# A change to a kernel

A Trainium2 kernel in raw Bass. Each change is traced through the code before it is run; then its result is given, and at the end why.

## The inputs

From the reference program:

~~~python
D_MODEL = 1024
BATCH = 1
SEQ = 256
DEPTH = 2
CHUNK = 64
N_EVEN = (DEPTH + 1) // 2
N_ODD = DEPTH // 2
POOL_WINDOWS = (2, 4, 8, 16)
N_POOL_GROUPS = 4
POOL_WIDTH = D_MODEL // 2
POOL_GROUP = POOL_WIDTH // N_POOL_GROUPS
SB_HEAD_DIM = 64
SB_HEADS = (D_MODEL // 2) // SB_HEAD_DIM
SB_WIDTH = SB_HEADS * SB_HEAD_DIM
SB_BLOCK = 128
IN_WIDTH = POOL_WIDTH + 3 * SB_WIDTH
MIX_WIDTH = POOL_WIDTH + SB_WIDTH
RW_HEAD = 64
RW_HEADS = D_MODEL // RW_HEAD
W_LORA = 64
A_LORA = 64
G_LORA = 160
GN_EPS = 64e-5
N_EXPERTS = 64
TOP_K = 8
N_GROUPS = 8
TOPK_GROUPS = 4
EXPERT_FF = 256
SHARED_FF = 256
ROUTED_SCALE = 2.5
MOE_BLOCK = 128
DN_ALPHA = (2.0 * DEPTH) ** 0.25
DN_BETA = (8.0 * DEPTH) ** -0.25
LN_EPS = 1e-5
kernel_name = 'hybrid_pool_stickbreak_rwkv7_moe'
~~~

The reference program's inputs, by name, type and shape:

~~~text
x: float32 [1, 256, 1024]
ln_mix_g: float32 [2, 1024]
ln_mix_b: float32 [2, 1024]
ln_ffn_g: float32 [2, 1024]
ln_ffn_b: float32 [2, 1024]
ab_w_in: float32 [1, 1024, 2048]
ab_pool_w: float32 [1, 4, 128, 128]
ab_pool_scale: float32 [1, 512]
ab_w_out: float32 [1, 1024, 1024]
rw_mu: float32 [1, 6, 1024]
rw_w_r: float32 [1, 1024, 1024]
rw_w_k: float32 [1, 1024, 1024]
rw_w_v: float32 [1, 1024, 1024]
rw_w_w1: float32 [1, 1024, 64]
rw_w_w2: float32 [1, 64, 1024]
rw_w0: float32 [1, 1024]
rw_a1: float32 [1, 1024, 64]
rw_a2: float32 [1, 64, 1024]
rw_a0: float32 [1, 1024]
rw_g1: float32 [1, 1024, 160]
rw_g2: float32 [1, 160, 1024]
rw_k_k: float32 [1, 1024]
rw_k_a: float32 [1, 1024]
rw_r_k: float32 [1, 16, 64]
rw_lnx_g: float32 [1, 1024]
rw_lnx_b: float32 [1, 1024]
rw_w_o: float32 [1, 1024, 1024]
moe_w_router: float32 [2, 1024, 64]
moe_e_bias: float32 [2, 64]
moe_w_gate: float32 [2, 64, 1024, 256]
moe_w_up: float32 [2, 64, 1024, 256]
moe_w_down: float32 [2, 64, 256, 1024]
moe_ws_gate: float32 [2, 1024, 256]
moe_ws_up: float32 [2, 1024, 256]
moe_ws_down: float32 [2, 256, 1024]
~~~

## The kernel

This version passes the check below. Parts that the changes do not touch are left out, as marked.

~~~python
import math
from contextlib import ExitStack
import numpy as np
import concourse.bass as bass
from concourse import mybir
P = 128
D = 1024
T = 256
TT = T // P
KT = D // P
E = 64
FF = 256
FT = FF // P
NG = 8
GE = E // NG
TOPG = 4
B = 64
# ... lines 18 to 23 stand in the diff
NCH = T // CH
ALPHA = 4.0 ** 0.25
LN_EPS = 1e-5
# ... lines 27 to 36 left out
AX = mybir.AxisListType.X
ds = bass.ds
class Link:
# ... lines 40 to 44 left out
    def sync(self):
        self.eng.wait_ge(self.sem, self.base + self.n)
    def enter(self, i, first, per):
        self.start, self.per = self.base + self.n, per
        self.base, self.n = self.start + (i - first) * per, 0
    def leave(self, count):
        assert self.n == self.per, (self.n, self.per)
        self.base, self.n = self.start + count * self.per, 0
def program(nc, a):
    ctx = ExitStack()
    with ctx:
        def sb(name, shape, dt=F32):
            return ctx.enter_context(nc.sbuf_tensor(name, shape, dt))
        def sem(name):
            return ctx.enter_context(nc.semaphore(name))
        X = sb("X", [P, TT, D])
        xT = sb("xT", [P, KT, T])
        GB = sb("GB", [P, 2, D])
        RING = sb("RING", [P, 3, 6144])
# ... lines 64 to 69 stand in the diff
        iotab = sb("iotab", [P, B])
        tri8 = sb("tri8", [P, NG, NG])
        MK = sb("MK", [P, 2, P])
# ... lines 73 to 80 left out
        ecol = sb("ecol", [P, 1])
        ioi = sb("ioi", [P, T + 1], I32)
        elist = sb("elist", [1, NOV], I32)
# ... lines 84 to 90 stand in the diff
            def __init__(self, buf, at=0, end=None):
                self.buf, self.at, self.end = buf, at, end
            def __call__(self, *shape):
# ... lines 94 to 103 left out
        am = Area(AR, 0, AFL)
# ... lines 105 to 120 left out
        top8 = am(TT, 8)
        SEL = am(TT, E)
        gsum = am(TT)
# ... lines 124 to 144 stand in the diff
        ax = Area(AR, 0, AFL)
        WB = ax(2, 2048)
        mix0 = ax.at
        a0_ = Area(AR, mix0, AFL)
        CAT = a0_(KT, T)
        UQK = a0_(12, T)
# ... lines 151 to 169 left out
        AT = a1_(KT, T)
        SG = a1_(KT, T)
# ... lines 172 to 261 left out
        def layer_norm(v, link, st):
            v.wait_ge(s_gb, 32 * (st + 1))
            for t in range(TT):
# ... lines 265 to 275 left out
                nc.vector.tensor_scalar(mv[:, 3:4], mv[:, 1:2], LN_EPS, None, ALU.add).then_inc(s_var, 1)
# ... lines 277 to 282 left out
                nc.vector.scalar_tensor_tensor(out=X[:, t, :], in0=X[:, t, :], scalar=mv[:, 2:3], in1=GB[:, 1, :],
                                               op0=ALU.mult, op1=ALU.add).then_inc(s_ln, 1)
# ... lines 285 to 288 left out
        def load_ln(sp, st):
# ... lines 290 to 293 left out
            sp.dma_start(GB[:, 0, :], g[l:l + 1, :].to_broadcast([P, D])).then_inc(s_gb, 16)
            sp.dma_start(GB[:, 1, :], b[l:l + 1, :].to_broadcast([P, D])).then_inc(s_gb, 16)
        def chunk(i):
            return WB[:, i % 2, :].rearrange("p (k c) -> p k c", k=KT)
        def load_chunk(sp, src, b, c):
            sp.dma_start(chunk(b), src[:, :, ds(c * CB, CB)]).then_inc(s_wl[b], 16)
# ... lines 300 to 329 left out
        def out_project(pe, x, base, l, tile_ready):
# ... lines 331 to 344 left out
            pe.sem_inc(s_res, 1)
        def copy_tiles(s, dst, tile0, iters):
            with s.Fori(0, iters) as i:
                for n in range(4):
                    s.wait_ge(s_pj, 4 * i + (tile0 + n + 1))
                    nc.scalar.copy(dst[:, ds(4 * i + n, 1), :], PS[:, 4 + n:5 + n, 0:T]).then_inc(s_pe, 1)
        def constants(g):
# ... lines 352 to 360 left out
            g.sem_inc(s_const, 1)
# ... lines 362 to 384 left out
            for lv in range(6):
# ... lines 386 to 390 left out
                for pattern, base, mult in (([[-2 * w, nb], [0, w]], 0, 1), ([[2 * w, nb], [0, w]], w - 1, -1)):
                    keep(hi, pattern, base, mult, ALU.is_ge)
# ... lines 393 to 398 stand in the diff
            link(nc.gpsimd.tensor_scalar(thr[:, :], ioi[:, 1:NR + 1], float(B), None, ALU.mult))
            link(nc.gpsimd.tensor_scalar(rbase[:, :], ioi[:, 1:NR + 1], -float(B), 1.0, ALU.mult, ALU.add))
            link.sync()
            g.sem_inc(s_const, 1)
# ... lines 403 to 418 left out
        def sp_mix0(sp):
# ... lines 420 to 426 left out
            sp.dma_start(EB[:, :, :].rearrange("p l e -> p (l e)"),
                         a["moe_e_bias"].rearrange("(o l) e -> o (l e)", o=1).to_broadcast([P, 2 * E])).then_inc(s_vec, 16)
# ... lines 429 to 444 left out
        def gp_mix0(g):
# ... lines 446 to 448 left out
            src, w = UQK[:, 0:4, :], 1
            for lv, dst in enumerate([WS1, WS2, WS1, WS2]):
# ... lines 451 to 455 left out
                nc.gpsimd.tensor_tensor(DIF[:, lv, :], DIF[:, lv, :], UQK[:, lv, :], ALU.subtract).then_inc(s_dif, 1)
                src, w = dst, 2 * w
# ... lines 458 to 504 left out
        def act_mix0(s):
            s.sem_inc(s_pe, 4)
# ... lines 507 to 509 left out
            def turned(q):
# ... lines 511 to 521 left out
            for n in range(4):
                s.wait_ge(s_pj, 12 + n + 1)
                nc.scalar.copy(V0[:, n % 2, (n // 2) * CB:(n // 2) * CB + CB], PS[:, 4 + n, 0:CB]).then_inc(s_pe, 1)
# ... lines 525 to 537 left out
        def dve_mix0(v, link):
# ... lines 539 to 541 left out
            for q in range(TT):
# ... lines 543 to 545 left out
                for n in range(4):
                    nc.vector.scalar_tensor_tensor(
                        out=ZM[:, 2 * n:2 * n + 2, :], in0=PS[:, 4 * q + n, :].rearrange("p (h k) -> p h k", h=2),
                        scalar=HD ** -0.5, in1=MQ[:, q:q + 1, :].to_broadcast([P, 2, T]),
                        op0=ALU.mult, op1=ALU.add).then_inc(s_zm, 1)
# ... lines 551 to 577 left out
        def sp_mix1(sp):
# ... lines 579 to 582 left out
            for dst, src in [(w1, a["rw_w_w1"][0].rearrange("(p k) c -> p k c", k=KT)),
                             (a1w, a["rw_a1"][0].rearrange("(p k) c -> p k c", k=KT)),
                             (w2[0:64, :], a["rw_w_w2"][0]), (a2[0:64, :], a["rw_a2"][0])]:
                sp.dma_start(dst, src).then_inc(s_lw, 16)
# ... lines 587 to 590 left out
            for src, ready in ((wr, (TK + 6, TK + 8, TR + 2, TR + 4)), (wv, (TR + 6, TR + 8, TV + 2, TV + 4))):
                for c in range(4):
                    sp.wait_ge(s_pj, ready[c])
                    load_chunk(sp, src, c % 2, c)
                    if src is wr and c == 1:
                        for dst, s_ in [(g1, a["rw_g1"][0].rearrange("(p k) c -> p k c", k=KT)),
                                        (g2a, a["rw_g2"][0][0:P, :]), (g2b[0:32, :], a["rw_g2"][0][P:160, :])]:
                            sp.dma_start(dst, s_).then_inc(s_lw, 16)
# ... lines 599 to 731 left out
        both = list(enumerate(pairs))
        def at(i, z, count=1, n=0):
# ... lines 734 to 799 left out
        def act_mix1(s):
# ... lines 801 to 809 left out
            for m in range(2):
                dst = (SG, AT)[m]
# ... lines 812 to 879 left out
        def gp_mix1(g):
# ... lines 881 to 896 left out
            g.sem_inc(r["residual_terms_ready"], FREE)
# ... lines 898 to 900 left out
            with g.Fori(0, NPASS) as i:
# ... lines 902 to 916 left out
                for z, b in both:
                    n = P * (2 * i + z)
                    dst = V1[:, :, ds(n, P)]
# ... lines 920 to 927 left out
                for z, b in both:
                    n = P * (2 * i + z)
                    dst = V1[:, :, ds(n, P)]
                    G.tensor_tensor(dst, dst, LGB[:, 1:2, ds(n, P)].to_broadcast([P, TT, P]),
                                    ALU.add).then_inc(r["residual_terms_ready"], 1)
            link.leave(NPASS)
        def pe_mix1(pe):
# ... lines 935 to 986 left out
            pe.sem_inc(r["gram_k_done"], FREE)
            pe.sem_inc(r["y_done"], FREE)
# ... lines 989 to 992 left out
            pe.sem_inc(r["pairs_done"], 1)
# ... lines 994 to 1002 left out
        def pe_pass(pe, i):
            mm = nc.tensor.matmul
            for z, b in both:
# ... lines 1006 to 1010 left out
                ins.then_inc(r["turned"], 1)
            def grams(z, m, bank, sem_):
# ... lines 1013 to 1018 left out
                ins.then_inc(sem_, 1)
# ... lines 1020 to 1048 left out
            for c in range(NCH):
                t, p0 = c // 2, CH * (c % 2)
                rows = slice(p0, p0 + CH)
                for z, b in both:
# ... lines 1053 to 1061 left out
                    if c:
                        pe.wait_ge(r["state_ready"], at(i, z, NCH - 1, c - 1))
                        ins = mm(PS[rows, 4 * z, 0:P], b.KR[:, t, 0, rows], b.SS[:, c, :], start=False, stop=True,
                                 skip_group_check=True)
# ... lines 1066 to 1082 left out
            for z, b in both:
                for t in range(TT):
                    o = t * P
                    for c in range(2):
                        rows = slice(c * CH, (c + 1) * CH)
                        mm(PS[rows, 4 * z + 3, o:o + P], b.KR[:, t, 1, rows], b.SS[:, 2 * t + c, :], start=True, stop=False,
                           skip_group_check=True)
                    for h in range(2):
                        hc = slice(h * HD, h * HD + HD)
                        mm(PS[:, 4 * z + 3, o + h * HD:o + h * HD + HD], b.NQ[:, h, t, 1, :], b.VP[:, t, hc],
                           start=False, stop=False, skip_group_check=True)
                        ins = mm(PS[:, 4 * z + 3, o + h * HD:o + h * HD + HD], b.MP[:, h, t, 1, :], b.UU[:, t, hc],
# ... lines 1095 to 1109 stand in the diff
            past = {n: l * count for n, count in per_layer.items()}
            st = 2 * l + 1
            wg, wu, wd = a["moe_w_gate"][l], a["moe_w_up"][l], a["moe_w_down"][l]
# ... lines 1113 to 1117 left out
            def load_gate_up(sp, e, slot):
                g, u, d = wslot(slot)
                sp.dma_start(g, gate_src(wg, e)).then_inc(q["gu_w"][slot], 16)
                sp.dma_start(u, gate_src(wu, e)).then_inc(q["gu_w"][slot], 16)
            def load_down(sp, e, slot):
                sp.dma_start(wslot(slot)[2], down_src(wd, e)).then_inc(q["dn_w"][slot], 16)
# ... lines 1124 to 1126 left out
            def prefetch(sp):
# ... lines 1128 to 1130 left out
                sp.dma_start(g, a["moe_ws_gate"][l].rearrange("(p k) f -> p k f", k=KT)).then_inc(q["shared_loaded"], 16)
                sp.dma_start(u, a["moe_ws_up"][l].rearrange("(p k) f -> p k f", k=KT)).then_inc(q["shared_loaded"], 16)
                sp.dma_start(d, a["moe_ws_down"][l].rearrange("(k p) d -> p k d", p=P)).then_inc(q["shared_loaded"], 16)
                if l == 0:
                    load_expert(sp, 0, 0)
            def loads(sp):
# ... lines 1137 to 1139 left out
                with sp.Fori(1, PAIRS // 2) as i:
                    for half in range(2):
                        sp.wait_ge(q["gate_up_done"], 2 * i + (half - 1) + past["gate_up_done"])
                        for s in range(2):
                            load_gate_up(sp, 4 * i + 2 * half + s, 2 * half + s)
                        sp.wait_ge(q["down1"], 2 * i + (half - 1) + past["down1"])
# ... lines 1146 to 1149 left out
                with sp.If(most > B):
                    sp.wait_ge(q["over_list"], 1)
                    rounds = nc.sync.value_load(cnti[0:1, 2 * l + 1:2 * l + 2], min_val=1, max_val=NOV // 2)
                    with sp.Fori(0, rounds) as i:
                        sp.wait_ge(q["over_free"], i + 1)
                        for s in range(2):
                            e = nc.sync.value_load(elist[0:1, ds(2 * i + s, 1)], min_val=0, max_val=E - 1)
                            g, u, d = wslot(s)
# ... lines 1158 to 1184 stand in the diff
                    for s in range(2):
                        ins = nc.tensor.matmul(PS[s * B:(s + 1) * B, bank, :], HT[:, f, s * B:(s + 1) * B],
# ... lines 1187 to 1236 stand in the diff
                pe.wait_ge(s_vec, 16 * 10)
                for t in range(TT):
                    for k in range(KT):
# ... lines 1240 to 1242 left out
                pe.wait_ge(q["shared_loaded"], 48 + past["shared_loaded"])
# ... lines 1244 to 1255 left out
                nc.tensor.matmul(PS[:, 4, 2 * E:3 * E], ones[:, :], MSK[:, 0, :], start=True, stop=False)
                nc.tensor.matmul(PS[:, 4, 2 * E:3 * E], ones[:, :], MSK[:, 1, :], start=False,
                                 stop=True).then_inc(q["rank_done"], 1)
# ... lines 1259 to 1279 stand in the diff
                with pe.If(most > B):
                    pe_over(pe)
                pe.wait_ge(q["scattered"], PAIRS + past["scattered"])
                pe.sem_inc(s_res, TT)
            def pe_over(pe):
                pe.wait_ge(q["over_dve"], 1)
                nc.tensor.matmul(PS[0:E, 4, 0:NR], before[0:E, 0:E], F1[0:E, 0, :], start=True, stop=False)
                nc.tensor.matmul(PS[0:E, 4, 0:NR], ones[0:E, 0:E], F1[0:E, 1, :], start=False,
                                 stop=True).then_inc(q["over_pe"], 1)
                pe.wait_ge(q["over_dve"], 2)
# ... lines 1290 to 1294 left out
                ins.then_inc(q["over_pe"], 1)
                pe.wait_ge(q["over_dve"], 3)
# ... lines 1297 to 1302 left out
                ins.then_inc(q["over_pe"], 1)
                pe.wait_ge(q["over_list"], 1)
                rounds = nc.tensor.value_load(cnti[0:1, 2 * l + 1:2 * l + 2], min_val=1, max_val=NOV // 2)
# ... lines 1306 to 1341 stand in the diff
                s.wait_ge(s_ln, TT * st)
                nc.scalar.copy(part(0), X[:, :, :].rearrange("p t d -> p (t d)")).then_inc(q["x_part"], 1)
                s.wait_ge(q["logits_done"], 1 + past["logits_done"])
                nc.scalar.activation(SCO[:, :, :].rearrange("p t e -> p (t e)"), PS[:, 4, 0:TT * E],
                                     ACT.Sigmoid).then_inc(q["scores_ready"], 1)
                for n in range(2):
                    s.wait_ge(q["x_rest"], n + 1 + past["x_rest"])
# ... lines 1349 to 1364 stand in the diff
                    s.wait_ge(q["over_list"], 1)
                    rounds = nc.scalar.value_load(cnti[0:1, 2 * l + 1:2 * l + 2], min_val=1, max_val=NOV // 2)
# ... lines 1367 to 1396 stand in the diff
                v.wait_ge(q["scores_ready"], 1 + past["scores_ready"])
                link(nc.vector.tensor_tensor(BIA[:, :, :], SCO[:, :, :], EB[:, l:l + 1, :].to_broadcast([P, TT, E]),
                                             ALU.add))
# ... lines 1400 to 1449 left out
                link(nc.vector.tensor_scalar(RKX[:, :, 0:E], RKX[:, :, 0:E], -1.0, None, ALU.add))
                link(nc.vector.tensor_copy(cnti[0:1, 2 * l:2 * l + 1], cntf[0:1, 0:1]))
# ... lines 1452 to 1480 stand in the diff
                link.sync()
                link(nc.vector.tensor_reduce(cntf[0:E, 1:2], F2[0:E, :], AX, ALU.add))
# ... lines 1483 to 1489 left out
                v.sem_inc(q["over_dve"], 1)
                v.wait_ge(q["over_pe"], 1)
# ... lines 1492 to 1506 left out
                v.sem_inc(q["over_dve"], 1)
                v.wait_ge(q["over_pe"], 2)
# ... lines 1509 to 1514 left out
                v.sem_inc(q["over_dve"], 1)
                v.wait_ge(q["over_pe"], 3)
                link(nc.vector.tensor_scalar(RKX[:, :, E:E + NOV],
                                             PS[:, 7, 0:2 * NOV].rearrange("p (t n) -> p t n", t=TT), -1.0, None, ALU.add))
# ... lines 1519 to 1543 stand in the diff
                for n in range(2):
                    g.wait_ge(q["x_part"], n + 1 + past["x_part"])
                    src = X[:, :, :].rearrange("p t d -> p (t d)") if n == 0 else XR
# ... lines 1547 to 1552 stand in the diff
        with nc.Block() as block:
            @block.sync
# ... lines 1555 to 1617 left out
~~~

## The check

Each version is built for the chip and then run in the instruction-level simulator with its race detector on. The run must end, and the outputs must be finite and agree with the reference within bounds. A version can fail by a data race, a semaphore race, a deadlock, NaN or inf, wrong values, a read of memory that it has not written, or a refusal by the build. The simulator fills memory that was never written with NaN and refuses most reads of bytes that still belong to an earlier tile.

## Change 1, to the kernel above

~~~diff
--- before.py
+++ after.py
@@ -18,6 +18,7 @@
 NR = T // B - 1
 NOV = T * 8 // B
 PAIRS = E // 2
+QUADS = E // 4
 H0 = 8
 HD = 64
 CH = 64
@@ -64,6 +65,8 @@
         WR = sb("WR", [P, 2, KT, E])
         EB = sb("EB", [P, 2, E])
         ident = sb("ident", [P, P])
+        identh = sb("identh", [P, P // 2])
+        identb = identh[:, :].bitcast(BF16)
         ones = sb("ones", [P, P])
         before = sb("before", [P, P])
         bones = sb("bones", [P, P])
@@ -84,7 +87,7 @@
         stat = sb("stat", [P, 2, 6])
         mv = sb("mv", [P, 4])
         cnti = sb("cnti", [1, 4], I32)
-        AFL = 24960
+        AFL = 25000
         AR = sb("AR", [P, AFL])
         PS = ctx.enter_context(nc.psum_tensor("PS", [P, 8, 512], F32))
         class Area:
@@ -124,21 +127,25 @@
         RKX = am(TT, E + NOV)
         GX = am(TT, E + NOV)
         HS = am(FT, T)
-        HSs = am(FT, T)
         XB = am(3 * TT * D // 2).bitcast(BF16).rearrange("p (n t d) -> p n t d", n=3, t=TT)
         XR = am(TT * D)
-        SEL1 = am(2 * TT * B).bitcast(BF16).rearrange("p (u t s b) -> p u t s b", u=2, t=TT, s=2)
-        SELG = am(2, TT, 2, B)
-        XG = am(KT, 2 * B)
+        SEL1 = am(2 * TT * B).bitcast(BF16).rearrange("p (t s b) -> p t s b", t=TT, s=4)
+        XG = am(KT, 4 * B)
         SIL = am(FF)
         HH = am(FF)
         HT = am(FT, 2 * B)
-        GT = am(TT, P)
-        Y = am(D)
+        OHT = am(TT * P).bitcast(BF16).rearrange("p (u t c) -> p u t c", u=2, t=TT)
+        YS = am(3 * D // 2).bitcast(BF16).rearrange("p (n d) -> p n d", n=3)
+        YR = XR[:, 0:D]
+        HSs = XR[:, D:D + FT * T].rearrange("p (f t) -> p f t", f=FT)
+        G3 = am(TT * (E + NOV) * 3 // 2).bitcast(BF16).rearrange("p (t e n) -> p t e n", t=TT, n=3)
+        GQ = am(TT * 4 * 3 // 2).bitcast(BF16).rearrange("p (t e n) -> p t e n", t=TT, n=3)
+        GR = am(TT, E)
+        GC = am(2)
         F1 = am(3, NR)
         OH = am(NR, NOV)
         OS = am(2, NOV)
-        TR4 = am(4, P)
+        TR4 = XR[:, D + FT * T:D + FT * T + 4 * P].rearrange("p (m t) -> p m t", m=4)
         F2 = am(E)
         CNT = am(E)
         cntf = am(2)
@@ -393,6 +400,7 @@
                     link.sync()
             for g_, win in enumerate((2, 4, 8, 16)):
                 link(nc.gpsimd.tensor_scalar(ICN[:, g_, :], ioi[:, 0:T], 1.0, float(win), ALU.add, ALU.min))
+            link(nc.gpsimd.tensor_copy(identb, ident[:, :]))
             link(nc.gpsimd.tensor_copy(iotab[:, :], ioi[:, 0:B]))
             link(nc.gpsimd.tensor_copy(iotap[:, :], ioi[:, 0:NOV]))
             link(nc.gpsimd.tensor_copy(ecol[:, :], ioi[:, T:T + 1]))
@@ -1095,15 +1103,15 @@
                                  start=False, stop=True, skip_group_check=True)
                 ins.then_inc(r["y_done"], 1)
         once = ["logits_done", "scores_ready", "mask_ready", "rank_done", "rank_ready", "count_ready",
-                "shared_gate_up", "shared_silu", "shared_hidden"]
-        by_pair = ["onehot_ready", "gathered0", "gathered1", "gathered0_copied", "gathered1_copied", "gate_up_done",
-                   "silu_ready", "hidden_ready", "turned", "hidden_copied", "gates_copied", "down0", "down1",
-                   "down0_copied", "down1_copied", "scattered"]
-        per_layer = {n: 1 for n in once} | {n: PAIRS for n in by_pair} | {"shared_loaded": 48, "x_part": 3, "x_rest": 2}
+                "shared_gate_up", "shared_silu", "shared_hidden", "gates_split"]
+        by_pair = ["gate_up_done", "silu_ready", "hidden_ready", "turned", "hidden_copied", "map_copied", "gates_ready",
+                   "down0", "down1", "high0", "high1", "rest0", "rest1", "middle0", "middle1", "low0", "low1", "scattered"]
+        by_quad = ["onehot_ready"] + [f"gathered{n}" for n in range(4)] + [f"gathered{n}_copied" for n in range(4)]
+        per_layer = {n: 1 for n in once} | {n: PAIRS for n in by_pair} | {n: QUADS for n in by_quad} | {"shared_loaded": 48, "x_part": 3, "x_rest": 2}
         moe_shared = {n: sem("moe_" + n) for n in per_layer} | {
             "gu_w": [sem(f"gate_up_loaded{s}") for s in range(4)],
             "dn_w": [sem(f"down_loaded{s}") for s in range(4)]}
-        per_layer |= {"gu_w": 32 * PAIRS // 2, "dn_w": 16 * PAIRS // 2}
+        per_layer |= {"gu_w": 32 * QUADS, "dn_w": 16 * QUADS, "map_copied": PAIRS, "gates_ready": PAIRS, "turned": PAIRS + 1}
         over_names = ["over_pe", "over_dve", "over_act", "over_loaded", "over_free", "over_link", "over_list"]
         def moe_view(l):
             q = moe_shared | {n: sem(f"l{l}_{n}") for n in over_names}
@@ -1158,27 +1166,45 @@
                             sp.dma_start(g, gate_src(wg, e)).then_inc(q["over_loaded"], 16)
                             sp.dma_start(u, gate_src(wu, e)).then_inc(q["over_loaded"], 16)
                             sp.dma_start(d, down_src(wd, e)).then_inc(q["over_loaded"], 16)
-            def gather(pe, half, sel):
+            def gather(pe, part):
+                for k in range(2):
+                    for t in range(TT):
+                        for n in range(3):
+                            ins = nc.tensor.matmul(PS[:, 7 - part % 2, k * 4 * B:(k + 1) * 4 * B],
+                                                   XB[:, n, t, 2 * part + k::KT],
+                                                   SEL1[:, t, :, :].rearrange("p s b -> p (s b)"),
+                                                   start=(t == 0 and n == 0), stop=(t == TT - 1 and n == 2))
+                return ins
+            def gather_two(pe, half):
                 for k in range(4):
                     for t in range(TT):
                         for n in range(3):
                             ins = nc.tensor.matmul(PS[:, 6 + half, k * 2 * B:(k + 1) * 2 * B],
-                                                   XB[:, n, t, 4 * half + k::KT], sel[:, t, :, :].rearrange("p s b -> p (s b)"),
+                                                   XB[:, n, t, 4 * half + k::KT],
+                                                   SEL1[:, t, 0:2, :].rearrange("p s b -> p (s b)"),
                                                    start=(t == 0 and n == 0), stop=(t == TT - 1 and n == 2))
                 return ins
-            def gate_up(pe, slots):
+            def gate_up(pe, slots, half):
                 for k in range(KT):
                     for s in range(2):
-                        ins = nc.tensor.matmul(PS[s * B:(s + 1) * B, 4, :], XG[:, k, s * B:(s + 1) * B],
+                        c = (2 * half + s) * B
+                        ins = nc.tensor.matmul(PS[s * B:(s + 1) * B, 4, :], XG[:, k, c:c + B],
                                                gate_and_up(slots[s])[:, k, :, :], start=(k == 0), stop=(k == KT - 1))
                 return ins
-            def turn(pe, buf):
+            def turn_hidden(pe):
                 for f in range(FT):
-                    nc.tensor.transpose(PS[:, 4, f * 2 * B:(f + 1) * 2 * B], HH[0:2 * B, f * P:(f + 1) * P],
-                                        ident[0:2 * B, 0:2 * B])
+                    ins = nc.tensor.transpose(PS[:, 4, f * 2 * B:(f + 1) * 2 * B], HH[0:2 * B, f * P:(f + 1) * P],
+                                              ident[0:2 * B, 0:2 * B])
+                return ins
+            map_bank = PS[:, 4, 256:384].bitcast(BF16)
+            def turn_map(pe, half):
+                sel = [SEL1[:, t, 2 * half:2 * half + 2, :].rearrange("p s b -> p (s b)") for t in range(TT)]
                 for t in range(TT):
-                    ins = nc.tensor.transpose(PS[0:2 * B, 4, T + t * P:T + (t + 1) * P],
-                                              SELG[:, buf, t, :, :].rearrange("p s b -> p (s b)"), ident[:, :])
+                    nc.tensor.transpose(map_bank[:, t * P:(t + 1) * P], sel[t], identb)
+                for t in range(TT):
+                    ins = nc.tensor.matmul(PS[:, 4, 384:390], sel[t],
+                                           GQ[:, t, 2 * half:2 * half + 2, :].rearrange("p e n -> p (e n)"),
+                                           start=(t == 0), stop=(t == TT - 1))
                 return ins
             def down(pe, slots, h, bank):
                 for f in range(FT):
@@ -1187,50 +1213,57 @@
                                                wslot(slots[s])[2][:, f, h * 512:(h + 1) * 512],
                                                start=(f == 0), stop=(f == FT - 1))
                 return ins
-            def scatter(pe, halves=range(2)):
-                for h in halves:
-                    for t in range(TT):
-                        ins = nc.tensor.matmul(PS[:, 2 * t + h, :], GT[0:2 * B, t, :],
-                                               Y[0:2 * B, h * 512:(h + 1) * 512], start=False, stop=True,
-                                               skip_group_check=True)
+            def scatter(pe, half, h):
+                for t in range(TT):
+                    for n in range(3):
+                        ins = nc.tensor.matmul(PS[:, 2 * t + h, :], OHT[:, half, t, :], YS[:, n, h * 512:(h + 1) * 512],
+                                               start=False, stop=True, skip_group_check=True)
                 return ins
-            def shared_down(pe):
-                pe.wait_ge(q["shared_hidden"], 1 + past["shared_hidden"])
+            def shared_down(pe, halves):
                 for t in range(TT):
-                    for h in range(2):
+                    for h in halves:
                         for f in range(FT):
                             nc.tensor.matmul(PS[:, 2 * t + h, :], HS[:, f, t * P:(t + 1) * P],
                                              wslot(-1)[2][:, f, h * 512:(h + 1) * 512], start=(f == 0), stop=(f == FT - 1))
-            def pe_pair(pe, i, half, first, last, use):
+            def pe_pair(pe, i, half, first, more, last, use):
                 slots = (2 * half, 2 * half + 1)
-                for n in range(2):
-                    pe.wait_ge(q[f"gathered{n}_copied"], i + 1 + past[f"gathered{n}_copied"])
+                if half == 0:
+                    for n in range(4):
+                        pe.wait_ge(q[f"gathered{n}_copied"], use + 1 + past[f"gathered{n}_copied"])
                 for s in slots:
                     pe.wait_ge(q["gu_w"][s], 32 * use + 32 + past["gu_w"])
-                if not first:
-                    pe.wait_ge(q["hidden_copied"], i + past["hidden_copied"])
-                    pe.wait_ge(q["gates_copied"], i + past["gates_copied"])
-                gate_up(pe, slots).then_inc(q["gate_up_done"], 1)
+                pe.wait_ge(q["map_copied"], i + 1 + past["map_copied"])
+                pe.wait_ge(q["gates_ready"], i + 1 + past["gates_ready"])
+                gate_up(pe, slots, half).then_inc(q["gate_up_done"], 1)
                 if first:
-                    shared_down(pe)
+                    pe.wait_ge(q["shared_hidden"], 1 + past["shared_hidden"])
+                    shared_down(pe, (0,))
                 else:
-                    pe.wait_ge(q["down0_copied"], i + past["down0_copied"])
-                    pe.wait_ge(q["down1_copied"], i + past["down1_copied"])
-                    scatter(pe).then_inc(q["scattered"], 1)
+                    pe.wait_ge(q["low0"], i + past["low0"])
+                    scatter(pe, 1 - half, 0)
                 pe.wait_ge(q["hidden_ready"], i + 1 + past["hidden_ready"])
-                turn(pe, half).then_inc(q["turned"], 1)
+                ins = turn_hidden(pe)
                 if not last:
-                    pe.wait_ge(q["onehot_ready"], i + 2 + past["onehot_ready"])
-                    gather(pe, 0, SEL1[:, 1 - half]).then_inc(q["gathered0"], 1)
+                    pe.wait_ge(q["onehot_ready"], use + half + 1 + past["onehot_ready"])
+                    ins = turn_map(pe, 1 - half)
+                ins.then_inc(q["turned"], 1)
+                if first:
+                    shared_down(pe, (1,))
+                else:
+                    pe.wait_ge(q["low1"], i + past["low1"])
+                    scatter(pe, 1 - half, 1).then_inc(q["scattered"], 1)
+                if half == 1 and more:
+                    for n in range(4):
+                        if n >= 2:
+                            pe.wait_ge(q[f"gathered{n - 2}_copied"], use + 2 + past[f"gathered{n - 2}_copied"])
+                        gather(pe, n).then_inc(q[f"gathered{n}"], 1)
                 for s in slots:
                     pe.wait_ge(q["dn_w"][s], 16 * use + 16 + past["dn_w"])
                 pe.wait_ge(q["hidden_copied"], i + 1 + past["hidden_copied"])
                 down(pe, slots, 0, 5).then_inc(q["down0"], 1)
-                if not last:
-                    gather(pe, 1, SEL1[:, 1 - half]).then_inc(q["gathered1"], 1)
-                if not last:
-                    pe.wait_ge(q["down0_copied"], i + 1 + past["down0_copied"])
-                down(pe, slots, 1, 6 if last else 5).then_inc(q["down1"], 1)
+                if half == 1 and more:
+                    pe.wait_ge(q["gathered3_copied"], use + 2 + past["gathered3_copied"])
+                down(pe, slots, 1, 6).then_inc(q["down1"], 1)
             def pe_moe(pe):
                 pe_transpose(pe, st)
                 pe.wait_ge(s_xT, 4 * (st + 1))
@@ -1259,21 +1292,25 @@
                 shared_in(u, 0, 0)
                 pe.wait_ge(q["onehot_ready"], 1 + past["onehot_ready"])
                 pe.wait_ge(q["x_part"], 3 + past["x_part"])
-                gather(pe, 0, SEL1[:, 0]).then_inc(q["gathered0"], 1)
-                gather(pe, 1, SEL1[:, 0]).then_inc(q["gathered1"], 1)
+                gather(pe, 0).then_inc(q["gathered0"], 1)
+                gather(pe, 1).then_inc(q["gathered1"], 1)
+                pe.wait_ge(q["rank_ready"], 1 + past["rank_ready"])
+                pe.wait_ge(q["gates_split"], 1 + past["gates_split"])
+                turn_map(pe, 0).then_inc(q["turned"], 1)
+                for n in range(2, 4):
+                    pe.wait_ge(q[f"gathered{n - 2}_copied"], 1 + past[f"gathered{n - 2}_copied"])
+                    gather(pe, n).then_inc(q[f"gathered{n}"], 1)
                 shared_in(u, 0, 1).then_inc(q["shared_gate_up"], 1)
-                pe.wait_ge(q["rank_ready"], 1 + past["rank_ready"])
-                pe_pair(pe, 0, 0, True, False, 0)
-                pe_pair(pe, 1, 1, False, False, 0)
-                with pe.Fori(1, PAIRS // 2 - 1) as i:
-                    pe_pair(pe, 2 * i, 0, False, False, i)
-                    pe_pair(pe, 2 * i + 1, 1, False, False, i)
-                pe_pair(pe, PAIRS - 2, 0, False, False, PAIRS // 2 - 1)
-                pe_pair(pe, PAIRS - 1, 1, False, True, PAIRS // 2 - 1)
-                pe.wait_ge(q["gates_copied"], PAIRS + past["gates_copied"])
+                pe_pair(pe, 0, 0, True, True, False, 0)
+                pe_pair(pe, 1, 1, False, True, False, 0)
+                with pe.Fori(1, QUADS - 1) as i:
+                    pe_pair(pe, 2 * i, 0, False, True, False, i)
+                    pe_pair(pe, 2 * i + 1, 1, False, True, False, i)
+                pe_pair(pe, PAIRS - 2, 0, False, False, False, QUADS - 1)
+                pe_pair(pe, PAIRS - 1, 1, False, False, True, QUADS - 1)
                 for h in range(2):
-                    pe.wait_ge(q[f"down{h}_copied"], PAIRS + past[f"down{h}_copied"])
-                    ins = scatter(pe, (h,))
+                    pe.wait_ge(q[f"low{h}"], PAIRS + past[f"low{h}"])
+                    ins = scatter(pe, 1, h)
                 ins.then_inc(q["scattered"], 1)
                 pe.wait_ge(q["count_ready"], 1 + past["count_ready"])
                 most = nc.tensor.value_load(cnti[0:1, 2 * l:2 * l + 1], min_val=0, max_val=T)
@@ -1306,36 +1343,48 @@
                 pe.sem_inc(q["over_free"], 1)
                 with pe.Fori(0, rounds) as i:
                     pe.wait_ge(q["over_dve"], 5 * i + 5)
-                    gather(pe, 0, SEL1[:, 0])
-                    gather(pe, 1, SEL1[:, 0]).then_inc(q["over_pe"], 1)
+                    gather_two(pe, 0)
+                    gather_two(pe, 1)
+                    turn_map(pe, 0).then_inc(q["over_pe"], 1)
                     pe.wait_ge(q["over_dve"], 5 * i + 6)
                     pe.wait_ge(q["over_loaded"], 96 * i + 96)
-                    gate_up(pe, (0, 1)).then_inc(q["over_pe"], 1)
+                    gate_up(pe, (0, 1), 0).then_inc(q["over_pe"], 1)
                     pe.wait_ge(q["over_dve"], 5 * i + 7)
-                    turn(pe, 0).then_inc(q["over_pe"], 1)
+                    turn_hidden(pe).then_inc(q["over_pe"], 1)
                     pe.wait_ge(q["over_dve"], 5 * i + 8)
                     for h in range(2):
                         ins = down(pe, (0, 1), h, 5 + h)
                     ins.then_inc(q["over_pe"], 1)
                     pe.wait_ge(q["over_dve"], 5 * i + 9)
-                    scatter(pe).then_inc(q["over_pe"], 1)
+                    for h in range(2):
+                        ins = scatter(pe, 0, h)
+                    ins.then_inc(q["over_pe"], 1)
                     pe.wait_ge(q["over_pe"], 5 * i + 8)
                     pe.sem_inc(q["over_free"], 1)
             def silu(sem_):
                 nc.scalar.activation(SIL[0:2 * B, :], PS[0:2 * B, 4, 0:FF], ACT.Silu).then_inc(sem_, 1)
-            def copy_gathered(eng_copy, half):
-                return eng_copy(XG[:, 4 * half:4 * half + 4, :].rearrange("p k b -> p (k b)"), PS[:, 6 + half, 0:8 * B])
-            def act_pair(s, i, half, last):
+            def copy_gathered(eng_copy, part):
+                return eng_copy(XG[:, 2 * part:2 * part + 2, :].rearrange("p k b -> p (k b)"), PS[:, 7 - part % 2, :])
+            def copy_map(s, buf):
+                nc.scalar.copy(OHT[:, buf, :, :].rearrange("p t c -> p (t c)"), map_bank).then_inc(q["map_copied"], 1)
+            def act_pair(s, i, half, more, last, use):
                 s.wait_ge(q["gate_up_done"], i + 1 + past["gate_up_done"])
                 silu(q["silu_ready"])
-                s.wait_ge(q["hidden_copied"], i + 1 + past["hidden_copied"])
-                nc.scalar.copy(GT[0:2 * B, :, :].rearrange("p t b -> p (t b)"),
-                               PS[0:2 * B, 4, T:2 * T]).then_inc(q["gates_copied"], 1)
-                s.wait_ge(q["down0"], i + 1 + past["down0"])
-                nc.scalar.copy(Y[0:2 * B, 0:512], PS[0:2 * B, 5, :]).then_inc(q["down0_copied"], 1)
                 if not last:
-                    s.wait_ge(q["gathered1"], i + 2 + past["gathered1"])
-                    copy_gathered(nc.scalar.copy, 1).then_inc(q["gathered1_copied"], 1)
+                    s.wait_ge(q["turned"], i + 2 + past["turned"])
+                    s.wait_ge(q["scattered"], i + past["scattered"])
+                    copy_map(s, 1 - half)
+                if half == 1 and more:
+                    for n in (1, 3):
+                        s.wait_ge(q[f"gathered{n}"], use + 2 + past[f"gathered{n}"])
+                        copy_gathered(nc.scalar.copy, n).then_inc(q[f"gathered{n}_copied"], 1)
+                for h in range(2):
+                    s.wait_ge(q[f"down{h}"], i + 1 + past[f"down{h}"])
+                    nc.scalar.copy(YS[:, 0, h * 512:(h + 1) * 512], PS[:, 5 + h, :]).then_inc(q[f"high{h}"], 1)
+                for h in range(2):
+                    c = slice(h * 512, (h + 1) * 512)
+                    s.wait_ge(q[f"rest{h}"], i + 1 + past[f"rest{h}"])
+                    nc.scalar.copy(YS[:, 1, c], YR[:, c]).then_inc(q[f"middle{h}"], 1)
             def act_moe(s):
                 part = lambda n: XB[:, n, :, :].rearrange("p t d -> p (t d)")
                 act_transpose_copy(s, st)
@@ -1349,16 +1398,20 @@
                     nc.scalar.copy(part(n + 1), XR).then_inc(q["x_part"], 1)
                 s.wait_ge(q["gathered1"], 1 + past["gathered1"])
                 copy_gathered(nc.scalar.copy, 1).then_inc(q["gathered1_copied"], 1)
+                s.wait_ge(q["turned"], 1 + past["turned"])
+                copy_map(s, 0)
+                s.wait_ge(q["gathered3"], 1 + past["gathered3"])
+                copy_gathered(nc.scalar.copy, 3).then_inc(q["gathered3_copied"], 1)
                 s.wait_ge(q["shared_gate_up"], 1 + past["shared_gate_up"])
                 nc.scalar.activation(HSs[:, :, :].rearrange("p f t -> p (f t)"), PS[:, 5, :],
                                      ACT.Silu).then_inc(q["shared_silu"], 1)
-                act_pair(s, 0, 0, False)
-                act_pair(s, 1, 1, False)
-                with s.Fori(1, PAIRS // 2 - 1) as i:
-                    act_pair(s, 2 * i, 0, False)
-                    act_pair(s, 2 * i + 1, 1, False)
-                act_pair(s, PAIRS - 2, 0, False)
-                act_pair(s, PAIRS - 1, 1, True)
+                act_pair(s, 0, 0, True, False, 0)
+                act_pair(s, 1, 1, True, False, 0)
+                with s.Fori(1, QUADS - 1) as i:
+                    act_pair(s, 2 * i, 0, True, False, i)
+                    act_pair(s, 2 * i + 1, 1, True, False, i)
+                act_pair(s, PAIRS - 2, 0, False, False, QUADS - 1)
+                act_pair(s, PAIRS - 1, 1, False, True, QUADS - 1)
                 s.wait_ge(q["count_ready"], 1 + past["count_ready"])
                 most = nc.scalar.value_load(cnti[0:1, 2 * l:2 * l + 1], min_val=0, max_val=T)
                 with s.If(most > B):
@@ -1367,30 +1420,48 @@
                     with s.Fori(0, rounds) as i:
                         s.wait_ge(q["over_pe"], 5 * i + 5)
                         silu(q["over_act"])
-            def onehot(v, link, i, buf, sem_, width=E):
-                spread = lambda m: m[:, :, ds(2 * i, 2)].rearrange("p t (s o) -> p t s o", o=1).to_broadcast([P, TT, 2, B])
-                io = iotab[:, :].rearrange("p (t s b) -> p t s b", t=1, s=1).to_broadcast([P, TT, 2, B])
-                link(nc.vector.tensor_tensor(SEL1[:, buf], spread(RKX), io, ALU.is_equal))
-                link.sync()
-                nc.vector.tensor_tensor(SELG[:, buf], SEL1[:, buf], spread(GX), ALU.mult).then_inc(sem_, 1)
-            def hidden(sem_):
-                nc.vector.tensor_tensor(HH[0:2 * B, :], SIL[0:2 * B, :], PS[0:2 * B, 4, FF:2 * FF],
-                                        ALU.mult).then_inc(sem_, 1)
+            def onehot(first, count, sem_):
+                spread = RKX[:, :, ds(first, count)].rearrange("p t (s o) -> p t s o", o=1).to_broadcast([P, TT, count, B])
+                io = iotab[:, :].rearrange("p (t s b) -> p t s b", t=1, s=1).to_broadcast([P, TT, count, B])
+                nc.vector.tensor_tensor(SEL1[:, :, 0:count, :], spread, io, ALU.is_equal).then_inc(sem_, 1)
+            def expert_gates(first, count):
+                return nc.vector.tensor_copy(GQ[:, :, 0:count, :].rearrange("p t e n -> p t (e n)"),
+                                             G3[:, :, ds(first, count), :].rearrange("p t e n -> p t (e n)"))
+            def split_gates(link, src, dst, rest):
+                link(nc.vector.tensor_copy(dst[:, :, :, 0], src))
+                link.sync()
+                link(nc.vector.tensor_tensor(rest, src, dst[:, :, :, 0], ALU.subtract))
+                link.sync()
+                link(nc.vector.tensor_copy(dst[:, :, :, 1], rest))
+                link.sync()
+                link(nc.vector.tensor_tensor(dst[:, :, :, 2], rest, dst[:, :, :, 1], ALU.subtract))
+            def slot_gates(buf):
+                nc.vector.tensor_reduce(GC[0:B, buf:buf + 1], PS[0:B, 4, 384:387], AX, ALU.add)
+                return nc.vector.tensor_reduce(GC[B:2 * B, buf:buf + 1], PS[B:2 * B, 4, 387:390], AX, ALU.add)
+            def hidden(buf, sem_):
+                nc.vector.scalar_tensor_tensor(out=HH[0:2 * B, :], in0=SIL[0:2 * B, :], scalar=GC[:, buf:buf + 1],
+                                               in1=PS[0:2 * B, 4, FF:2 * FF], op0=ALU.mult, op1=ALU.mult).then_inc(sem_, 1)
             def copy_hidden():
                 return nc.vector.tensor_copy(HT[:, :, :].rearrange("p f b -> p (f b)"), PS[:, 4, 0:FT * 2 * B])
-            def dve_pair(v, link, i, half, more, last):
+            def dve_pair(v, i, half, more, last, use):
                 v.wait_ge(q["silu_ready"], i + 1 + past["silu_ready"])
-                hidden(q["hidden_ready"])
-                v.wait_ge(q["turned"], i + 1 + past["turned"])
+                v.wait_ge(q["gates_ready"], i + 1 + past["gates_ready"])
+                hidden(half, q["hidden_ready"])
+                v.wait_ge(q["turned"], i + 2 + past["turned"])
                 copy_hidden().then_inc(q["hidden_copied"], 1)
                 if not last:
-                    v.wait_ge(q["gathered0"], i + 2 + past["gathered0"])
-                    copy_gathered(nc.vector.tensor_copy, 0).then_inc(q["gathered0_copied"], 1)
-                if more:
-                    onehot(v, link, i + 2, half, q["onehot_ready"])
-                v.wait_ge(q["down1"], i + 1 + past["down1"])
-                nc.vector.tensor_copy(Y[0:2 * B, 512:1024],
-                                      PS[0:2 * B, 6 if last else 5, :]).then_inc(q["down1_copied"], 1)
+                    slot_gates(1 - half).then_inc(q["gates_ready"], 1)
+                if half == 0 and more:
+                    expert_gates(4 * use + 4, 4)
+                    onehot(4 * use + 4, 4, q["onehot_ready"])
+                if half == 1 and more:
+                    for n in (0, 2):
+                        v.wait_ge(q[f"gathered{n}"], use + 2 + past[f"gathered{n}"])
+                        copy_gathered(nc.vector.tensor_copy, n).then_inc(q[f"gathered{n}_copied"], 1)
+                for h in range(2):
+                    v.wait_ge(q[f"high{h}"], i + 1 + past[f"high{h}"])
+                    nc.vector.tensor_tensor(YR[:, h * 512:(h + 1) * 512], PS[:, 5 + h, :], YS[:, 0, h * 512:(h + 1) * 512],
+                                            ALU.subtract).then_inc(q[f"rest{h}"], 1)
             def dve_route(v, link):
                 pair = lambda m: m[:, :, :].rearrange("p t e -> p (t e)")
                 byg = lambda m: m[:, :, :].rearrange("p t (g e) -> p (t g) e", e=GE)
@@ -1452,29 +1523,34 @@
                 link.sync()
                 v.sem_inc(q["rank_ready"], 1)
                 v.sem_inc(q["count_ready"], 1)
-                onehot(v, link, 0, 0, q["onehot_ready"])
-                onehot(v, link, 1, 1, q["onehot_ready"])
+                onehot(0, 4, q["onehot_ready"])
+                split_gates(link, GX[:, :, 0:E], G3[:, :, 0:E, :], GR[:, :, :])
+                link.sync()
+                expert_gates(0, 4).then_inc(q["gates_split"], 1)
             def dve_moe(v, link):
                 dve_transpose_copy(v, st)
                 dve_route(v, link)
                 v.wait_ge(q["gathered0"], 1 + past["gathered0"])
                 copy_gathered(nc.vector.tensor_copy, 0).then_inc(q["gathered0_copied"], 1)
+                v.wait_ge(q["turned"], 1 + past["turned"])
+                slot_gates(0).then_inc(q["gates_ready"], 1)
+                v.wait_ge(q["gathered2"], 1 + past["gathered2"])
+                copy_gathered(nc.vector.tensor_copy, 2).then_inc(q["gathered2_copied"], 1)
                 v.wait_ge(q["shared_silu"], 1 + past["shared_silu"])
                 nc.vector.tensor_tensor(HS[:, :, :].rearrange("p f t -> p (f t)"),
                                         HSs[:, :, :].rearrange("p f t -> p (f t)"), PS[:, 0, :],
                                         ALU.mult).then_inc(q["shared_hidden"], 1)
-                dve_pair(v, link, 0, 0, True, False)
-                dve_pair(v, link, 1, 1, True, False)
-                with v.Fori(1, PAIRS // 2 - 1) as i:
-                    link.enter(i, 1, 2)
-                    dve_pair(v, link, 2 * i, 0, True, False)
-                    dve_pair(v, link, 2 * i + 1, 1, True, False)
-                link.leave(PAIRS // 2 - 2)
-                dve_pair(v, link, PAIRS - 2, 0, False, False)
-                dve_pair(v, link, PAIRS - 1, 1, False, True)
+                dve_pair(v, 0, 0, True, False, 0)
+                dve_pair(v, 1, 1, True, False, 0)
+                with v.Fori(1, QUADS - 1) as i:
+                    dve_pair(v, 2 * i, 0, True, False, i)
+                    dve_pair(v, 2 * i + 1, 1, True, False, i)
+                dve_pair(v, PAIRS - 2, 0, False, False, QUADS - 1)
+                dve_pair(v, PAIRS - 1, 1, False, True, QUADS - 1)
                 most = nc.vector.value_load(cnti[0:1, 2 * l:2 * l + 1], min_val=0, max_val=T)
                 with v.If(most > B):
                     dve_over(v, Link(v, q["over_link"]))
+            OVER_STEPS = 12
             def dve_over(v, link):
                 v.wait_ge(q["scattered"], PAIRS + past["scattered"])
                 link(nc.vector.tensor_tensor(F2[0:E, :], ident[0:E, 0:E], CNT[0:E, :], ALU.mult))
@@ -1519,25 +1595,40 @@
                 link(nc.vector.tensor_copy(GX[:, :, E:E + NOV],
                                            PS[:, 7, 2 * NOV:4 * NOV].rearrange("p (t n) -> p t n", t=TT)))
                 link.sync()
+                split_gates(link, GX[:, :, E:E + NOV], G3[:, :, E:E + NOV, :], GR[:, :, 0:NOV])
+                link.sync()
                 v.sem_inc(q["over_dve"], 1)
                 v.sem_inc(q["over_list"], 1)
                 rounds = nc.vector.value_load(cnti[0:1, 2 * l + 1:2 * l + 2], min_val=1, max_val=NOV // 2)
                 with v.Fori(0, rounds) as i:
-                    link.enter(i, 0, 4)
+                    link.enter(i, 0, OVER_STEPS)
                     v.wait_ge(q["over_free"], i + 1)
-                    onehot(v, link, i + PAIRS, 0, q["over_dve"])
+                    expert_gates(2 * i + E, 2)
+                    onehot(2 * i + E, 2, q["over_dve"])
                     v.wait_ge(q["over_pe"], 5 * i + 4)
-                    link(copy_gathered(nc.vector.tensor_copy, 0))
-                    copy_gathered(nc.vector.tensor_copy, 1).then_inc(q["over_dve"], 1)
+                    for h in range(2):
+                        link(nc.vector.tensor_copy(XG[:, 4 * h:4 * h + 4, 0:2 * B],
+                                                   PS[:, 6 + h, :].rearrange("p (k b) -> p k b", k=4)))
+                    link(nc.vector.tensor_copy(OHT[:, 0, :, :].rearrange("p t c -> p (t c)"), map_bank))
+                    link(slot_gates(0))
+                    link.sync()
+                    v.sem_inc(q["over_dve"], 1)
                     v.wait_ge(q["over_act"], i + 1)
-                    hidden(q["over_dve"])
+                    hidden(0, q["over_dve"])
                     v.wait_ge(q["over_pe"], 5 * i + 6)
-                    link(copy_hidden())
-                    nc.vector.tensor_copy(GT[0:2 * B, :, :].rearrange("p t b -> p (t b)"),
-                                          PS[0:2 * B, 4, T:2 * T]).then_inc(q["over_dve"], 1)
+                    copy_hidden().then_inc(q["over_dve"], 1)
                     v.wait_ge(q["over_pe"], 5 * i + 7)
-                    link(nc.vector.tensor_copy(Y[0:2 * B, 0:512], PS[0:2 * B, 5, :]))
-                    nc.vector.tensor_copy(Y[0:2 * B, 512:1024], PS[0:2 * B, 6, :]).then_inc(q["over_dve"], 1)
+                    for h in range(2):
+                        c = slice(h * 512, (h + 1) * 512)
+                        link(nc.vector.tensor_copy(YS[:, 0, c], PS[:, 5 + h, :]))
+                        link.sync()
+                        link(nc.vector.tensor_tensor(YR[:, c], PS[:, 5 + h, :], YS[:, 0, c], ALU.subtract))
+                        link.sync()
+                        link(nc.vector.tensor_copy(YS[:, 1, c], YR[:, c]))
+                        link.sync()
+                        link(nc.vector.tensor_tensor(YS[:, 2, c], YR[:, c], YS[:, 1, c], ALU.subtract))
+                    link.sync()
+                    v.sem_inc(q["over_dve"], 1)
                 link.leave(NOV // 2)
             def gp_moe(g):
                 part = lambda n: XB[:, n, :, :].rearrange("p t d -> p (t d)")
@@ -1547,6 +1638,11 @@
                     if n:
                         g.wait_ge(q["x_rest"], 1 + past["x_rest"])
                     nc.gpsimd.tensor_tensor(XR, src, part(n), ALU.subtract).then_inc(q["x_rest"], 1)
+                with g.Fori(0, PAIRS) as i:
+                    for h in range(2):
+                        c = slice(h * 512, (h + 1) * 512)
+                        g.wait_ge(q[f"middle{h}"], i + 1 + past[f"middle{h}"])
+                        nc.gpsimd.tensor_tensor(YS[:, 2, c], YR[:, c], YS[:, 1, c], ALU.subtract).then_inc(q[f"low{h}"], 1)
             return dict(load_expert=load_expert, prefetch=prefetch, loads=loads, pe=pe_moe, gp=gp_moe, act=act_moe, dve=dve_moe)
         moe = [moe_view(l) for l in range(2)]
         out_t = a["out"][0].rearrange("(t p) d -> p t d", p=P)
~~~

### Trace

1. Inventory, in diff order.
- Constants: `QUADS` = 16. `identh`/`identb` is a bf16 identity; `AFL` goes to 25000.
- Arena: `SEL1` takes four experts and `XG` 4*B columns. `OHT`, `YS`, `G3`, `GQ`, `GR`, `GC` are new. `YR`, `HSs` and `TR4` alias `XR`.
- Semaphores: `map_copied`, `gates_ready`, `gates_split`, `high/rest/middle/low`, and `gathered0..3` counted by quad.
- PE: `gather` on banks 7 and 6, `turn_map` in bank 4, three-part `scatter`, and `shared_down` split by half.
- ACT, DVE and GpSimd pair bodies, and the overflow loop.

2. Shapes. `NOV` = 32. `SEL1` is 256 floats, so 512 bf16 = 2*4*64. `OHT` is 512 = 2*2*128, `YS` 3072 = 3*1024, `G3` 576 = 2*96*3, `GQ` 24. The `XR` aliases end at 1024+512+512 = 2048, exactly its size. The arena's net growth is 430 floats, while `AFL` grows by 40. The prior slack and the other `sb` sizes are left out, so no total can be formed.

3. Is `identb` written before use? GpSimd copies `ident` into it ahead of `s_const`, and the transpose reads bf16 data, bf16 identity and bf16 output. In each map row every pair of 2-byte outputs fills an aligned word, as the Trainium skill's PSUM page asks. The gate matmul follows the transposes with `start=(t == 0)`, and no other start falls between its two halves, so its sum holds.

4. Counts. `turned` has 1 at the start and 32 from pairs, giving 33 = `PAIRS + 1`. `map_copied` and `gates_ready` have 1+31 = 32. `onehot_ready` has 1+15 = 16, as has each `gathered`. `scattered` has 31+1 = 32. Each of `high`, `rest`, `middle`, `low` has 32. The bases for layer 1 agree.

5. Can `SEL1` or `GQ` be overwritten early? At pair 0 DVE waits `turned` >= 2, which follows `turn_map(pe, 1)`. All four gathers of the quad precede it on PE, whose matmuls complete in order. The middle pair 14 waits for 16 in the same way. At use 14 the slice starts at 60 and ends at 64. Closed by `v.wait_ge(q["turned"], i + 2 + ...)`.

6. Banks 5 to 7. At pair 1 PE waits `low1` >= 1 before gather 1 enters bank 6; `low1` follows `middle1`, `rest1` and `high1`, so both readers of that bank are done. Gather 3 waits `gathered1_copied` >= 2, and `down` into bank 6 waits `gathered3_copied` >= 2. Bank 7 alternates under `gathered0_copied` and `gathered2_copied`. In pair 0 bank 5 is rewritten after `shared_hidden`, in the later pairs only after `low0`. All ordered.

7. Can `YR` or `YS` be lost? DVE rewrites `YR` at pair i after `high{h}`, which follows `down{h}` of that pair. PE had waited `low0` and `low1` >= i before it, so GpSimd had finished its reads. `YS` is rewritten after `down`, behind the previous scatter. `HSs` is written once ACT has copied `XR` for `x_part` 3. Order holds here too.

8. Deadlock at pair 1? PE runs `scatter(.., 0)`, the turns, `scatter(.., 1)`, then gathers 0 and 1. ACT passes `scattered` >= 1 and serves 1 and 3 before it waits on `down0`. DVE serves 0 and 2. The last pair, 31, has neither map nor gather. No cycle appears. `OHT` buffer 1-half is rewritten only after `scattered` >= i, so its reader is done.

9. Bank 4, against PE first. `gate_up` waits `map_copied` and `gates_ready` i+1, and `hidden_copied` was awaited in the preceding pair. PE is ordered against both readers.

10. Bank 4, reader against reader. After `turned` = i+2, ACT runs `copy_map`, reading `PS[:, 4, 256:384]` on all partitions. DVE runs `copy_hidden`, reading `PS[:, 4, 0:256]`, then `slot_gates`, reading columns 384:390. Does anything separate them? The removed ACT lines were `s.wait_ge(q["hidden_copied"], i + 1 + ...)` ahead of the read of bank 4. The new ones wait `turned` and `scattered` >= i. At pair 0 `scattered` >= 0 is already true, so both engines are released by the same increment to 2. At pair 14 `scattered` >= 14 depends on `low1` of pair 13, not on DVE's copy in pair 14. The prologue repeats it: `turned` >= 1 releases both `copy_map(s, 0)` and `slot_gates(0)`.

11. Is that a fault when both only read? The Trainium skill's PSUM page says that ScalarE and VectorE accesses to one bank and quadrant at once collide, read against read included, at disjoint columns too. All four quadrants are shared here. Nothing orders the pair, so it stands as an unordered bank conflict, in the prologue first. Whether the detector counts two reads is not shown by the printed code.

12. Remaining places. The shared down weights are now read for h=1 after the first pair's `turned`; the lines that reload slots first are left out, so nothing rests on them. Overflow: links are 4+8 = 12 = `OVER_STEPS`, and `over_pe` 4..8 and `over_dve` 5..9 match. Folding the gate into `hidden` keeps the value, since `GC` holds the sum of three parts and empty slots receive 0.

13. Weighing. Data flow, counts and values close. The only open fault is bank 4, read by ACT and DVE without order once the `hidden_copied` wait is gone; it arises in the prologue and in 31 pairs. The forecast is a PSUM bank conflict, with real doubt because both sides are reads.

Verdict before the run: it fails with a data race (chance of passing: 46 in 100).

### Result

The version failed with a data race.

~~~text
PsumBankConflict: PSUM bank conflict (core 0): Activation READ(PS) and the earlier DVE READ(PS) both use PSUM bank 4, partitions 0-31, and nothing orders them: the earlier instruction is DVE instruction #85 and engine Activation is only synchronized with DVE instructions through #83.
Prior Instruction I-1980 : DVE TensorReduce wait:S[moe_turned]>=1 out=[dt.float32@AR_set+24686:[[25000, 64], [1, 1]]] in=[dt.float32@PS_set+2432:[[4096, 64], [1, 3]]] op=AluOpType.add axis=AxisListType.X 
Current Instruction I-887 : ACT TensorCopy wait:S[moe_turned]>=1 out=[dt.bfloat16@AR_set+44932:[[50000, 128], [1, 256]]] in=[dt.bfloat16@PS_set+4608:[[8192, 128], [1, 256]]]  update:S[moe_map_copied]++1
~~~

## Trying a fix

Step 10 found it, prologue included. The message pairs ACT's `copy_map(s, 0)` with DVE instruction #85, the partition 0-63 reduce of `slot_gates(0)`, in bank 4; both carry `moe_turned` >= 1. ACT must wait for `gates_ready`, there and in `act_pair`, where that count also covers `copy_hidden`.

~~~diff
--- before.py
+++ after.py
@@ -1373,4 +1373,5 @@
                 if not last:
                     s.wait_ge(q["turned"], i + 2 + past["turned"])
+                    s.wait_ge(q["gates_ready"], i + 2 + past["gates_ready"])
                     s.wait_ge(q["scattered"], i + past["scattered"])
                     copy_map(s, 1 - half)
@@ -1400,4 +1401,5 @@
                 copy_gathered(nc.scalar.copy, 1).then_inc(q["gathered1_copied"], 1)
                 s.wait_ge(q["turned"], 1 + past["turned"])
+                s.wait_ge(q["gates_ready"], 1 + past["gates_ready"])
                 copy_map(s, 0)
                 s.wait_ge(q["gathered3"], 1 + past["gathered3"])
~~~

`gates_ready` reaches 1 in the prologue and i + 2 in pair i, after both DVE reads of bank 4, so ACT's map read follows them. DVE needs only `silu_ready` and `turned` first, both already served, so no cycle forms. No count or space changes. The main risk is a hidden second fault: the shared down weights are read after `turned`, whose count moved by one, and the left-out load lines likely guard their slot. Chance of passing: 66 in 100.

The patched version passed the check.

The pass confirms that nothing else in this run fails the check; it was not run on a chip, and neither wait was tested alone. The patch cures the fault: both map copies now follow DVE's reads. "DVE needs only `silu_ready` and `turned` first" is inexact: `dve_pair` also waits `gates_ready`, DVE's own earlier increment. The worry about the shared down weights was a guess at left-out lines.

## Why change 1 failed

The rule comes from the message and from the Trainium skill's PSUM page: ScalarE and VectorE may not access one bank and 32-partition quadrant at once, reads included.

The old ACT wait on `hidden_copied` gave this order for the gate copy; the prologue had no such pair of reads. On a chip an overlap raises `PSUM_COLLISION` and mostly returns wrong data to the readers, by that page; whether these short reads overlap there is not run.

The trace in hindsight. Step 10 decided it, and step 11 supplied the rule for two reads at disjoint columns. The result settles the doubt about the detector: two reads do count. The recount agrees: arena growth 3246 - 2816 = 430, `turned` 33, 12 links per overflow round, conflicts possible in 31 pairs. Step 2 left the arena total open on left-out lines; the patched version builds with the same `AFL`. Step 12 left the reload of the shared down weights open, and the pass shows no race there in the simulator.

To carry over. When a change lets ScalarE and VectorE both access one PSUM bank in the same 32-partition quadrant, at whatever columns and even if both only read, look for an order between the two, direct or through other engines, in the prologue as well as the loop. A common TensorE increment that both wait for orders neither after the other. When a wait on another reader's semaphore is replaced by a wait on the producer, check whether it was what kept the readers apart.
